# Four gated FFNs, windowed attention and retention, joined by layer norms

A Trainium2 kernel in raw Bass, and a series of changes to it. Each change is traced through the code, then its result is given.

The kernel takes 256 tokens through FFN, attention and retention layers with hand-placed semaphores. SP streams 173 weight slots of [128, 2048] through a ring of four. For each slot ScalarE writes a high part (`split_hi`, or `first_slot_hi` for slot 0) and VectorE the remainder (`split_lo`, or `first_slot_lo`), and TensorE forms each product with the weights from three matmuls over these parts and those of the activations. `hi_ready`, `lo_ready` and `slots_used` count slots and so order the ring, while further counters order the eight PSUM banks and the softmax, transpose and norm steps between engines. The FFN, attention and retention tensors share one SBUF region, and GpSimd issues the attention and retention constant loads and part of the norm arithmetic.

## The inputs

The reference program's inputs, by name, type and shape:

~~~text
x: float32 [1, 256, 1024]
ln_g: float32 [2, 3, 1024]
ln_b: float32 [2, 3, 1024]
ffn1_w_gate_up: float32 [2, 1024, 5632]
ffn1_w_down: float32 [2, 2816, 1024]
ffn2_w_gate_up: float32 [2, 1024, 5632]
ffn2_w_down: float32 [2, 2816, 1024]
attn_w_qkv: float32 [1, 1024, 1280]
attn_b_qkv: float32 [1, 1280]
attn_sinks: float32 [1, 16]
attn_w_o: float32 [1, 1024, 1024]
attn_b_o: float32 [1, 1024]
ret_w_qkvg: float32 [1, 1024, 6144]
ret_w_o: float32 [1, 2048, 1024]
~~~

## The kernel

This version passes the check below. Parts that the changes do not touch are left out, as marked.

~~~python
import concourse.bass as bass
from concourse import mybir
from contextlib import ExitStack
P = 128
D = 1024
SEQ = 256
NT = SEQ // P
KD = D // P
FFN = 2816
HC = 256
NCH = FFN // HC
KF = FFN // P
NH, NKV, DH = 16, 2, 64
NB = NH // 2
RH, RQ, RV = 4, 256, 512
SLOT = 2048
RING = 4
BANK = 512
ALPHA = (2.0 * 2) ** 0.25
LN_EPS, GN_EPS = 1e-5, 1e-6
FFN_SLOTS = 2 * NCH + KF // 2
ATT_SLOTS = 1 + 4 + 4
RET_SLOTS = 24 + 8
FFN_BASE = [0, FFN_SLOTS + ATT_SLOTS, 2 * FFN_SLOTS + ATT_SLOTS, 3 * FFN_SLOTS + ATT_SLOTS + RET_SLOTS]
ATT_BASE = FFN_SLOTS
RET_BASE = 3 * FFN_SLOTS + ATT_SLOTS
N_SLOTS = 4 * FFN_SLOTS + ATT_SLOTS + RET_SLOTS
FFN_NORM = [0, 2, 3, 5]
ATT_NORM, RET_NORM = 1, 4
N_NORMS = 6
END_SLOT = [FFN_SLOTS, ATT_BASE + ATT_SLOTS, FFN_BASE[1] + FFN_SLOTS, FFN_BASE[2] + FFN_SLOTS,
            RET_BASE + RET_SLOTS, N_SLOTS]
def trunk(nc, x, weights, norm_rows, norm_cols, att_cols, sinks, att_rows, ident_in, mask_in, rope_in, decay_in, out):
    f32 = mybir.dt.float32
    f32r = mybir.dt.float32r
    ALU = mybir.AluOpType
    ACT = mybir.ActivationFunctionType
    AX = mybir.AxisListType
    ctx = ExitStack()
    with ctx:
        def sb(name, shape, dt=f32, within=ctx):
            return within.enter_context(nc.sbuf_tensor(name, shape, dt))
        def sem(name):
            return ctx.enter_context(nc.semaphore(name))
# ... lines 45 to 63 left out
        def ffn_tensors(f):
            with ExitStack() as r:
                return [sb(f"{n}{f}", s, d, r) for n, s, d in (
                    ("hT_hi", [P, KF, SEQ], f32r), ("hT_lo", [P, KF, SEQ], f32r),
                    ("silu_gate", [P, NT, HC], f32), ("h_nat", [P, NT, HC], f32))]
        ffn_bufs = [ffn_tensors(f) for f in range(4)]
        with ExitStack() as r:
            oT_hi = sb("oT_hi", [P, NB, SEQ], f32r, r)
            oT_lo = sb("oT_lo", [P, NB, SEQ], f32r, r)
            q_nat = sb("q_nat", [P, NT, BANK], f32, r)
            qT = sb("qT", [P, NB, SEQ], f32, r)
            k_twice = sb("k_twice", [P, NT, NKV, 2, DH], f32, r)
            kT = sb("kT", [P, NKV, 2, SEQ], f32, r)
            v_nat = sb("v_nat", [P, NT, NKV * DH], f32, r)
            probs = sb("probs", [P, 3, 768], f32, r)
            pT1 = sb("pT1", [P, 2, 2, 4, P], f32, r)
            pT0 = sb("pT0", [P, 2, 4, P], f32, r)
            mask = sb("mask", [P, 2 * P], f32, r)
            bo_row = sb("bo_row", [P, D], f32, r)
            bv_row = sb("bv_row", [P, NKV * DH], f32, r)
            bq_col = sb("bq_col", [P, NB + NKV], f32, r)
            sink = sb("sink", [P, NB, 4], f32, r)
            neg_sink = sb("neg_sink", [P, NB, 4], f32, r)
            neg_peak = sb("neg_peak", [P, 3, 4], f32, r)
            sink_less = sb("sink_less", [P, 3, 4], f32, r)
            sink_exp = sb("sink_exp", [P, 3, 4], f32, r)
            sums = sb("sums", [P, 3, 4], f32, r)
            total = sb("total", [P, 3, 4], f32, r)
            inv = sb("inv", [P, 3, 4], f32, r)
        with ExitStack() as r:
            scT = sb("scT", [P, RH, 384], f32, r)
            rv = sb("rv", [P, NT, RV], f32, r)
            silu_g = sb("silu_g", [P, NT, RV], f32, r)
            y_nat = sb("y_nat", [P, NT, RV], f32, r)
            decay = sb("decay", [P, RH, 384], f32, r)
            rope = sb("rope", [P, NT, 2, P], f32, r)
            with ExitStack() as early:
                rqkT = sb("rqkT", [P, 16, SEQ], f32, early)
                by_cos = sb("by_cos", [P, BANK], f32, early)
                by_sin = sb("by_sin", [P, BANK], f32, early)
                rot = sb("rot", [P, NT, BANK], f32, early)
            gT_hi = sb("gT_hi", [P, 16, SEQ], f32r, r)
            gT_lo = sb("gT_lo", [P, 16, SEQ], f32r, r)
        ps = [ctx.enter_context(nc.psum_tensor(f"bank{b}", [P, BANK], f32)) for b in range(8)]
        Y = [[ps[4 + 2 * t + n] for n in range(2)] for t in range(NT)]
        first_raw = [sem(f"first_raw{i}") for i in range(3)]
        first_hi = sem("first_hi")
        first_lo = sem("first_lo")
        raw_loaded = [sem(f"raw_loaded{i}") for i in range(RING)]
        x_loaded = [sem(f"x_loaded{t}") for t in range(NT)]
        ident_loaded = sem("ident_loaded")
        cols_loaded = sem("cols_loaded")
        rows_loaded = sem("rows_loaded")
        att_consts = sem("att_consts")
        ret_consts = sem("ret_consts")
        hi_ready = sem("hi_ready")
        lo_ready = sem("lo_ready")
# ... lines 121 to 147 left out
        qT_psum = sem("qT_psum")
        qT_ready = sem("qT_ready")
        scores_ready = sem("scores_ready")
        soft_step = sem("soft_step")
        peaks_ready = sem("peaks_ready")
        exps_ready = sem("exps_ready")
        probs_ready = sem("probs_ready")
        pT_psum = sem("pT_psum")
        pT1_ready = sem("pT1_ready")
        pT0_ready = sem("pT0_ready")
        o_psum = sem("o_psum")
        oT_hi_ready = sem("oT_hi_ready")
        oT_ready = sem("oT_ready")
        rot_step = sem("rot_step")
        rot_ready = sem("rot_ready")
# ... lines 163 to 181 left out
        def used(s):
            return s + 1
        block = ctx.enter_context(nc.Block())
        @block.sync
        def _(sp):
            def load(s, i=0):
                if s >= RING:
                    sp.wait_ge(lo_ready, s - RING + 1 + RING * i)
                sp.dma_start(w_raw[:, s % RING, :], weights[bass.ds((s + RING * i) * P, P), :]).then_inc(raw_loaded[s % RING], 16)
            for k in range(4):
                at = slice(k * BANK, (k + 1) * BANK)
                sp.dma_start(w_raw[:, 0, at], weights[0:P, at]).then_inc(first_raw[k] if k < 3 else raw_loaded[0], 16)
            for s in range(1, RING):
                load(s)
# ... lines 196 to 208 left out
        def _(pe):
            def three(bank, hi, lo, whi, wlo, start, stop):
                nc.tensor.matmul(bank, hi, whi, start=start, stop=False)
                nc.tensor.matmul(bank, hi, wlo, start=False, stop=False)
                return nc.tensor.matmul(bank, lo, whi, start=False, stop=stop)
            def part(s, t, width, act_hi, act_lo, k, at, banks, start, stop, halves=None):
                tok = slice(t * P, (t + 1) * P)
                for n in halves or range(len(banks)):
                    w = slice(at * width + n * BANK, at * width + min(width, (n + 1) * BANK))
                    done = three(banks[n][:, 0:min(width, BANK)], act_hi[:, k, tok], act_lo[:, k, tok],
                                 w_hi[:, s % RING, w], w_lo[:, s % RING, w], start, stop)
                return done
            def wait_slot(s, i=0):
                pe.wait_ge(lo_ready, s + 1 + RING * i)
# ... lines 223 to 230 left out
            def norm_number(norm, t):
                return NT * (norm + 1) + t
            def opening(base, spec, norm):
                for t in range(NT):
                    number = norm_number(norm, t)
                    for j, (width, banks, parts) in enumerate(spec):
# ... lines 237 to 240 left out
                        if t == 0 and base + j > 0:
                            wait_slot(base + j)
                        for k0, first, last in parts:
                            if (j, k0) in ((0, 0), (0, 4), (1, 4)):
                                pe.wait_ge(xT_ready, 2 * number + 1 + k0 // 4)
                            for k in range(4):
                                if t == 0 and base + j == 0:
                                    pe.wait_ge(*((first_lo, k + 1) if k < 3 else (lo_ready, 1)))
                                done = part(base + j, t, width, xT_hi, xT_lo, k0 + k, k0 + k - parts[0][0], [banks[t]],
                                            first and k == 0, last and k == 3)
                        if t == 1:
                            done.then_inc(slots_used, 1)
            def closing(base, act_hi, act_lo, k0, norm):
                for t in range(NT):
                    for n in range(2):
                        for j in range(2):
                            if t == 0 and n == 0:
                                wait_slot(base + j)
                            if t == 1 and n == 1 and j == 1 and norm < N_NORMS - 1:
                                x_transposes(norm_number(norm, 0), 0, z)
                            for k in range(2):
                                done = part(base + j, t, D, act_hi, act_lo, k0 + 2 * j + k, k, Y[t], False,
                                            j == 1 and k == 1, halves=(n,))
                            if t == 1 and n == 1:
                                done.then_inc(slots_used, 1)
                        if (t, n) != (1, 1):
                            done.then_inc(y_ready, 1)
            def output_slot(s, act_hi, act_lo, k0, first):
                wait_slot(s)
                for t in range(NT):
                    for k in range(2):
                        done = part(s, t, D, act_hi, act_lo, k0 + k, k, Y[t], first and k == 0, False)
                done.then_inc(slots_used, 1)
            def half_chunk(s, half, banks, i=0):
                wait_slot(s, i)
                for t in range(NT):
                    for k in range(4):
                        done = part(s, t, BANK, xT_hi, xT_lo, 4 * half + k, k, [banks[t]],
                                    half == 0 and k == 0, half == 1 and k == 3)
                done.then_inc(slots_used, 1)
            def ffn(f):
                base = FFN_BASE[f]
# ... lines 283 to 313 left out
            def attention():
# ... lines 315 to 319 left out
                pe.wait_ge(kv_nat, NT)
                for g in range(NKV):
                    for t in range(NT):
                        done = nc.tensor.transpose(ps[0][:, (2 * g + t) * P:(2 * g + t + 1) * P],
                                                   k_twice[:, t, g, :, :].rearrange("p a b -> p (a b)"), ident[:])
                done.then_inc(kT_psum, 1)
                def q_transposes(n):
                    pe.wait_ge(q_nat_ready, n + 1)
                    for b in range(4):
                        for t in range(NT):
                            c = (2 * (b % 2) + t) * P
                            done = nc.tensor.transpose(ps[(2, 6)[n] + b // 2][:, c:c + P], q_nat[:, t, b * P:(b + 1) * P], ident[:])
                    done.then_inc(qT_psum, 1)
                def scores(b):
                    bank1, bank0 = ((ps[4], ps[5]), (ps[0], ps[1]))[b % 2]
                    if b == 0:
                        pe.wait_ge(kT_ready, 1)
                    if b % 4 == 0:
                        pe.wait_ge(qT_ready, b // 4 + 1)
                    if b >= 2:
                        pe.wait_ge(peaks_ready, b - 1)
                    g = b // 4
                    nc.tensor.matmul(bank1[:], qT[:, b, P:2 * P], kT[:, g, :, :].rearrange("p j k -> p (j k)"),
                                     start=True, stop=True)
                    nc.tensor.matmul(bank0[:, 0:2 * P], qT[:, b, 0:P], kT[:, g, :, 0:P],
                                     start=True, stop=True).then_inc(scores_ready, 1)
                def p_transposes(b):
                    pe.wait_ge(probs_ready, b + 1)
                    if b == 0:
                        pe.wait_ge(qT_ready, 1)
                    else:
                        pe.wait_ge(pT1_ready, b)
                        pe.wait_ge(pT0_ready, b)
                    for j in range(2):
                        for kb in range(2):
                            nc.tensor.transpose(ps[2][:, (2 * j + kb) * P:(2 * j + kb + 1) * P],
                                                probs[:, b % 3, j * 256 + kb * P:j * 256 + (kb + 1) * P], ident[:])
                    for j in range(2):
                        done = nc.tensor.transpose(ps[3][:, j * P:(j + 1) * P],
                                                   probs[:, b % 3, 512 + j * P:512 + (j + 1) * P], ident[:])
                    done.then_inc(pT_psum, 1)
                def values(g):
# ... lines 362 to 385 left out
                values(1)
                pe.wait_ge(oT_ready, 1)
                pe.wait_ge(peaks_ready, NB)
                for d in range(2):
                    output_slot(base + 5 + d, oT_hi, oT_lo, 2 * d, d == 0)
                pe.wait_ge(oT_ready, 2)
                closing(base + 7, oT_hi, oT_lo, 4, ATT_NORM)
            def retention():
# ... lines 394 to 415 left out
                def ret_values(h):
                    pe.wait_ge(scT_ready, RH)
                    pe.wait_ge(rv_ready, 2 * h + 2)
                    if h:
                        pe.wait_ge(yn_ready, 2 * h)
                    nc.tensor.matmul(ps[6][:], scT[:, h, 0:P], rv[:, 0, :], start=True, stop=True)
                    nc.tensor.matmul(ps[7][:], scT[:, h, P:2 * P], rv[:, 0, :], start=True, stop=False)
                    nc.tensor.matmul(ps[7][:], scT[:, h, 2 * P:3 * P], rv[:, 1, :], start=False, stop=True).then_inc(ry_psum, 1)
                def gated_transposes(h, banks):
                    pe.wait_ge(gated_ready, 2 * h + 2)
# ... lines 426 to 466 left out
                for d in range(6):
                    pe.wait_ge(gT_ready, RH - 1)
                    pe.wait_ge(yn_ready, 2 * RH)
                    output_slot(base + 24 + d, gT_hi, gT_lo, 2 * d, d == 0)
                    if d == 0:
                        gated_transposes(3, [ps[0], ps[1]])
                pe.wait_ge(gT_ready, RH)
                closing(base + 30, gT_hi, gT_lo, 12, RET_NORM)
            pe.wait_ge(ident_loaded, 16)
# ... lines 476 to 484 left out
        def _(act):
            def split_hi(s, i=0):
                if s >= N_SLOTS:
                    return
                act.wait_ge(raw_loaded[s % RING], 16 * (s // RING + 1) + 16 * i)
                if s >= RING:
                    act.wait_ge(slots_used, used(s - RING) + RING * i)
                nc.scalar.activation(w_hi[:, s % RING, :], w_raw[:, s % RING, :], ACT.Copy).then_inc(hi_ready, 1)
            def first_slot_hi(k):
                act.wait_ge(first_raw[k] if k < 3 else raw_loaded[0], 16)
                at = slice(k * BANK, (k + 1) * BANK)
                nc.scalar.activation(w_hi[:, 0, at], w_raw[:, 0, at], ACT.Copy).then_inc(first_hi if k < 3 else hi_ready, 1)
            def first_x_hi(t):
                act.wait_ge(xT_psum, 2 * t + 2)
                nc.scalar.activation(xT_hi[:, 4:8, t * P:(t + 1) * P], ps[2 + t][:].rearrange("p (k q) -> p k q", k=4),
                                     ACT.Copy).then_inc(xT_b_hi, 1)
# ... lines 501 to 511 left out
            def ffn(f):
                base = FFN_BASE[f]
                hT_hi, _, silu_gate, _ = ffn_bufs[f]
                def silu(c, i=0):
                    act.wait_ge(slots_used, used(base + 2 * c + 1) + RING * i)
                    if f or c:
                        act.wait_ge(h_ready, 2 * (NCH * f + c) + 4 * i)
                    for t in range(NT):
                        nc.scalar.activation(silu_gate[:, t, :], ps[2 * (c % 2) + t][:, 0:HC], ACT.Silu).then_inc(silu_ready, 1)
                def hidden_hi(c, bank, i=0):
                    act.wait_ge(hT_psum, NCH * f + c + 1 + 2 * i)
                    at = bass.ds(2 * c + 4 * i, 2) if not isinstance(i, int) else slice(2 * c, 2 * c + 2)
                    nc.scalar.activation(hT_hi[:, at, :], bank[:].rearrange("p (b q) -> p b q", b=2), ACT.Copy).then_inc(hT_hi_ready, 1)
# ... lines 525 to 546 left out
            def ending(norm):
                if norm == N_NORMS - 1:
                    return
                norm_hi(norm, 0)
                split_hi(END_SLOT[norm] + 2)
                norm_hi(norm, 1)
            def attention():
                base = ATT_BASE
                def q_copy(n):
                    act.wait_ge(slots_used, used(base + (2, 4)[n]))
                    if n:
                        act.wait_ge(qT_psum, 1)
                    for t in range(NT):
                        done = nc.scalar.activation(q_nat[:, t, :], ps[(2, 6)[n] + t][:], ACT.Copy)
                    done.then_inc(q_nat_ready, 1)
                def exps(b):
                    act.wait_ge(peaks_ready, b + 1)
                    for i, (c, w) in enumerate(((0, 256), (256, 256), (512, P), (640, P))):
                        nc.scalar.activation(probs[:, b % 3, c:c + w], probs[:, b % 3, c:c + w], ACT.Exp, scale=-1.0,
                                             bias=neg_peak[:, b % 3, i:i + 1], accum_out=sums[:, b % 3, i:i + 1])
                    nc.scalar.activation(sink_exp[:, b % 3, :], sink_less[:, b % 3, :], ACT.Exp).then_inc(exps_ready, 1)
                def pT1_copy(b):
                    act.wait_ge(pT_psum, b + 1)
                    if b == 4:
                        act.wait_ge(o_psum, 1)
                    nc.scalar.activation(pT1[:, :, :, b % 4, :].rearrange("p k j q -> p j k q"),
                                         ps[2][:].rearrange("p (j k q) -> p j k q", j=2, k=2), ACT.Copy).then_inc(pT1_ready, 1)
                def o_hi(g):
                    act.wait_ge(o_psum, g + 1)
                    for t in range(NT):
                        nc.scalar.activation(oT_hi[:, 4 * g:4 * g + 4, t * P:(t + 1) * P],
                                             ps[(7, 3)[g] - t][:].rearrange("p (b q) -> p b q", b=4), ACT.Copy).then_inc(oT_hi_ready, 1)
# ... lines 579 to 582 left out
                act.wait_ge(kz_ready, 1)
                act.wait_ge(att_consts, 16 * 5)
                for g in range(NKV):
                    for j in range(2):
                        rows = slice(j * DH, (j + 1) * DH)
                        done = nc.scalar.activation(kT[rows, g, j, :], ps[0][rows, g * SEQ:(g + 1) * SEQ], ACT.Identity,
                                                    bias=bq_col[rows, NB + g:NB + g + 1])
                done.then_inc(kT_ready, 1)
                split_hi(base + 5)
                exps(0)
                split_hi(base + 6)
                exps(1)
                q_copy(1)
                for b in range(NB):
                    if b + 2 < NB:
                        exps(b + 2)
                    pT1_copy(b)
                    if b == 0:
                        split_hi(base + 7)
                    if b == 2:
                        split_hi(base + 8)
                    if b == 5:
                        o_hi(0)
                o_hi(1)
                split_hi(base + 9)
                split_hi(base + 10)
                ending(ATT_NORM)
            def retention():
                base = RET_BASE
                def rqk_copy(c):
                    act.wait_ge(rqkT_psum, c + 1)
                    for half in range(2):
                        done = nc.scalar.activation(rqkT[:, 4 * c + 2 * half:4 * c + 2 * half + 2, :],
                                                    ps[4 + half][:].rearrange("p (b q) -> p b q", b=2), ACT.Copy)
                    done.then_inc(rqkT_ready, 1)
                def v_copy(h):
                    act.wait_ge(slots_used, used(base + 9 + 4 * h))
                    if h:
                        act.wait_ge(ry_psum, h)
                    for t in range(NT):
                        nc.scalar.activation(rv[:, t, :], ps[t][:], ACT.Copy).then_inc(rv_ready, 1)
                def silu_of_g(h):
                    act.wait_ge(slots_used, used(base + 11 + 4 * h))
                    if h:
                        act.wait_ge(gated_ready, 2 * h)
                    for t in range(NT):
                        nc.scalar.activation(silu_g[:, t, :], ps[2 + t][:], ACT.Silu).then_inc(silu_g_ready, 1)
                def gated_hi(h, banks):
                    act.wait_ge(gT_psum, h + 1)
                    for half in range(2):
                        nc.scalar.activation(gT_hi[:, 4 * h + 2 * half:4 * h + 2 * half + 2, :],
                                             banks[half][:].rearrange("p (b q) -> p b q", b=2), ACT.Copy).then_inc(gT_hi_ready, 1)
                for s in (3, 4, 5, 6):
                    split_hi(base + s)
                rqk_copy(0)
                split_hi(base + 7)
                rqk_copy(1)
                split_hi(base + 8)
                split_hi(base + 9)
                rqk_copy(2)
                split_hi(base + 10)
                split_hi(base + 11)
                rqk_copy(3)
                for h in range(RH):
                    split_hi(base + 12 + 4 * h)
                    v_copy(h)
                    split_hi(base + 13 + 4 * h)
                    split_hi(base + 14 + 4 * h)
                    silu_of_g(h)
                    split_hi(base + 15 + 4 * h)
                    gated_hi(h, [ps[4], ps[5]] if h < RH - 1 else [ps[0], ps[1]])
                for s in range(28, RET_SLOTS + 2):
                    split_hi(base + s)
                ending(RET_NORM)
            act.dma_start(x_nat[:, 0, :], x[0:P, :]).then_inc(x_loaded[0], 16)
            act.dma_start(ident[:], ident_in).then_inc(ident_loaded, 16)
            act.dma_start(x_nat[:, 1, :], x[P:2 * P, :]).then_inc(x_loaded[1], 16)
            first_slot_hi(0)
# ... lines 661 to 673 left out
        def _(dve):
            def split_lo(s, i=0):
                if s >= N_SLOTS:
                    return
                dve.wait_ge(hi_ready, s + 1 + RING * i)
                nc.vector.tensor_tensor(w_lo[:, s % RING, :], w_raw[:, s % RING, :], w_hi[:, s % RING, :],
                                        ALU.subtract).then_inc(lo_ready, 1)
            def first_slot_lo(k):
                dve.wait_ge(first_hi if k < 3 else hi_ready, min(k, 2) + 1 if k < 3 else 1)
                at = slice(k * BANK, (k + 1) * BANK)
                nc.vector.tensor_tensor(w_lo[:, 0, at], w_raw[:, 0, at], w_hi[:, 0, at],
                                        ALU.subtract).then_inc(first_lo if k < 3 else lo_ready, 1)
            def x_parts(number, t, source_a, source_b):
                tok = slice(t * P, (t + 1) * P)
                nc.vector.tensor_copy(xT_hi[:, 0:4, tok], source_a).then_inc(xT_a_hi, 1)
                dve.wait_ge(xT_a_hi, number + 1)
                nc.vector.tensor_tensor(xT_lo[:, 0:4, tok], source_a, xT_hi[:, 0:4, tok], ALU.subtract).then_inc(xT_ready, 1)
                dve.wait_ge(xT_b_hi, number + 1)
                nc.vector.tensor_tensor(xT_lo[:, 4:8, tok], source_b, xT_hi[:, 4:8, tok], ALU.subtract).then_inc(xT_ready, 1)
            def first_x(t):
                dve.wait_ge(xT_psum, 2 * t + 1)
                x_parts(t, t, *(ps[2 * half + t][:].rearrange("p (k q) -> p k q", k=4) for half in range(2)))
            def norm_sum(norm, t, n):
                index = NT * norm + t
                if (t, n) == (1, 1):
                    dve.wait_ge(slots_used, END_SLOT[norm])
                else:
                    dve.wait_ge(y_ready, 3 * norm + 2 * t + n + 1)
# ... lines 702 to 712 left out
            def norm_moments(norm, t):
                dve.wait_ge(sums_ready, 4 * (NT * norm + t) + 4)
                nc.vector.bn_aggr(moments[:, t, :], stats[:, t, :, :].rearrange("p a b -> p (a b)")).then_inc(stats_ready, 1)
            def norm_apply(norm, t):
                dve.wait_ge(rstd_ready, NT * norm + t + 1)
                for n in range(2):
                    half = slice(n * BANK, (n + 1) * BANK)
                    nc.vector.tensor_scalar(z[:, t, half], z[:, t, half], moments[:, t, 0:1], rstd[:, t, :],
                                            ALU.subtract, ALU.mult).then_inc(xhat_ready, 1)
# ... lines 722 to 732 left out
            def ending(norm):
                if norm == N_NORMS - 1:
                    return
                for n in range(2):
                    norm_sum(norm, 0, n)
                norm_moments(norm, 0)
                norm_apply(norm, 0)
                norm_sum(norm, 1, 0)
                norm_parts(norm, 0)
                norm_sum(norm, 1, 1)
                norm_moments(norm, 1)
                split_lo(END_SLOT[norm] + 2)
                norm_apply(norm, 1)
                norm_parts(norm, 1)
# ... lines 747 to 774 left out
                def hidden_lo(c, bank, i=0):
                    dve.wait_ge(hT_hi_ready, NCH * f + c + 1 + 2 * i)
                    at = bass.ds(2 * c + 4 * i, 2) if not isinstance(i, int) else slice(2 * c, 2 * c + 2)
                    nc.vector.tensor_tensor(hT_lo[:, at, :], bank[:].rearrange("p (b q) -> p b q", b=2), hT_hi[:, at, :],
                                            ALU.subtract).then_inc(hT_ready, 1)
# ... lines 780 to 801 left out
            def attention():
                base = ATT_BASE
                step = [0]
                def link(instruction):
                    step[0] += 1
                    instruction.then_inc(soft_step, 1)
                    dve.wait_ge(soft_step, step[0])
                def q_scaled(n):
                    dve.wait_ge(qT_psum, n + 1)
                    for b in range(4):
                        done = nc.vector.tensor_scalar(qT[:, 4 * n + b, :], ps[(2, 6)[n] + b // 2][:, (b % 2) * SEQ:(b % 2 + 1) * SEQ],
                                                       bq_col[:, 4 * n + b:4 * n + b + 1], -DH ** -0.5, ALU.add, ALU.mult)
                    done.then_inc(qT_ready, 1)
                def peaks(b):
                    bank1, bank0 = ((ps[4], ps[5]), (ps[0], ps[1]))[b % 2]
                    dve.wait_ge(scores_ready, b + 1)
                    if b >= 3:
                        dve.wait_ge(pT_psum, b - 2)
                    p1 = probs[:, b % 3, 0:512].rearrange("p (j k) -> p j k", j=2)
                    p0 = probs[:, b % 3, 512:768].rearrange("p (j k) -> p j k", j=2)
                    for j in range(2):
                        nc.vector.tensor_tensor_reduce(out=p1[:, j, :], in0=bank1[:, j * 256:(j + 1) * 256], in1=mask[:],
                                                       scale=1.0, scalar=neg_sink[:, b, j:j + 1], op0=ALU.add, op1=ALU.min,
                                                       accum_out=neg_peak[:, b % 3, j:j + 1])
                    for j in range(2):
                        done = nc.vector.tensor_tensor_reduce(out=p0[:, j, :], in0=bank0[:, j * P:(j + 1) * P],
                                                              in1=mask[:, P:2 * P], scale=1.0,
                                                              scalar=neg_sink[:, b, 2 + j:3 + j], op0=ALU.add, op1=ALU.min,
                                                              accum_out=neg_peak[:, b % 3, 2 + j:3 + j])
                    link(done)
                    nc.vector.tensor_tensor(sink_less[:, b % 3, :], neg_peak[:, b % 3, :], neg_sink[:, b, :],
                                            ALU.subtract).then_inc(peaks_ready, 1)
# ... lines 834 to 841 left out
                def pT0_copy(b):
                    dve.wait_ge(pT_psum, b + 1)
                    if b == 4:
                        dve.wait_ge(o_psum, 1)
                    nc.vector.tensor_copy(pT0[:, :, b % 4, :], ps[3][:, 0:256].rearrange("p (j q) -> p j q", j=2)).then_inc(pT0_ready, 1)
                def o_lo(g):
                    for t in range(NT):
                        dve.wait_ge(oT_hi_ready, 2 * g + t + 1)
                        at = (slice(None), slice(4 * g, 4 * g + 4), slice(t * P, (t + 1) * P))
                        done = nc.vector.tensor_tensor(oT_lo[at], ps[(7, 3)[g] - t][:].rearrange("p (b q) -> p b q", b=4),
                                                       oT_hi[at], ALU.subtract)
                    done.then_inc(oT_ready, 1)
                nc.vector.memset(kT[:], 0.0).then_inc(kz_ready, 1)
                split_lo(base + 3)
                dve.wait_ge(att_consts, 16 * 5)
                link(nc.vector.tensor_scalar(neg_sink[:], sink[:], -1.0, None, ALU.mult))
                dve.wait_ge(slots_used, used(base))
                for t in range(NT):
                    for j in range(2):
                        nc.vector.tensor_copy(k_twice[:, t, :, j, :], ps[t][:, 0:P].rearrange("p (g d) -> p g d", g=NKV))
                    nc.vector.tensor_tensor(v_nat[:, t, :], ps[t][:, P:2 * P], bv_row[:], ALU.add).then_inc(kv_nat, 1)
                split_lo(base + 4)
                q_scaled(0)
# ... lines 865 to 891 left out
            def retention():
                base = RET_BASE
                step = [0]
                def turn(c):
                    dve.wait_ge(slots_used, used(base + 2 * c + 1))
                    if c:
                        dve.wait_ge(rqkT_psum, c)
                    for t in range(NT):
                        halves = ps[2 * (c % 2) + t][:].rearrange("p (h f) -> p h f", f=P)
                        cos, sin = (rope[:, t, j:j + 1, :].broadcast_to([P, 4, P]) for j in range(2))
                        if c or t:
                            dve.wait_ge(rot_ready, 2 * c + t)
                        nc.vector.tensor_tensor(by_cos[:].rearrange("p (h f) -> p h f", f=P), halves, cos, ALU.mult)
                        nc.vector.tensor_tensor(by_sin[:].rearrange("p (h f) -> p h f", f=P), halves, sin,
                                                ALU.mult).then_inc(rot_step, 1)
                        c4, s4, r4 = (a.rearrange("p (h e f) -> p h e f", h=2, e=2) for a in (by_cos[:], by_sin[:], rot[:, t, :]))
                        dve.wait_ge(rot_step, step[0] + 1)
                        nc.vector.tensor_tensor(r4[:, :, 0, :], c4[:, :, 0, :], s4[:, :, 1, :], ALU.subtract).then_inc(rot_step, 1)
                        nc.vector.tensor_tensor(r4[:, :, 1, :], s4[:, :, 0, :], c4[:, :, 1, :], ALU.add).then_inc(rot_ready, 1)
                        step[0] += 2
                def decayed(h):
                    dve.wait_ge(scT_psum, h + 1)
                    nc.vector.tensor_tensor(scT[:, h, :], ps[6 + h % 2][:, 0:384], decay[:, h, :], ALU.mult).then_inc(scT_ready, 1)
                def group_stats(h):
                    dve.wait_ge(ry_psum, h + 1)
# ... lines 917 to 928 left out
                def gated(h):
                    for t in range(NT):
                        dve.wait_ge(silu_g_ready, 2 * h + t + 1)
                        dve.wait_ge(yn_ready, 2 * h + t + 1)
                        nc.vector.tensor_tensor(y_nat[:, t, :], y_nat[:, t, :], silu_g[:, t, :], ALU.mult).then_inc(gated_ready, 1)
                def gated_lo(h, banks):
                    for half in range(2):
                        dve.wait_ge(gT_hi_ready, 2 * h + half + 1)
                        at = slice(4 * h + 2 * half, 4 * h + 2 * half + 2)
                        done = nc.vector.tensor_tensor(gT_lo[:, at, :], banks[half][:].rearrange("p (b q) -> p b q", b=2),
                                                       gT_hi[:, at, :], ALU.subtract)
                    done.then_inc(gT_ready, 1)
                split_lo(base + 3)
                split_lo(base + 4)
                dve.wait_ge(ret_consts, 32)
                turn(0)
                split_lo(base + 5)
                split_lo(base + 6)
                turn(1)
                split_lo(base + 7)
                split_lo(base + 8)
# ... lines 950 to 983 left out
        def _(pool):
            def rows_for(norm):
                for j, row in enumerate((gain_row, bias_row)):
                    pool.dma_start(row[:], norm_rows[j, norm:norm + 1, :].broadcast_to([P, D])).then_inc(rows_loaded, 16)
            def reciprocal_roots(norm):
                for t in range(NT):
                    index = NT * norm + t
                    pool.wait_ge(stats_ready, index + 1)
                    nc.gpsimd.tensor_tensor(rstd[:, t, :], moments[:, t, 1:2], eps_pow[:, 0:1], ALU.add).then_inc(var_ready, 1)
                    pool.wait_ge(var_ready, index + 1)
                    nc.gpsimd.tensor_tensor(rstd[:, t, :], rstd[:, t, :], eps_pow[:, 2:3], ALU.pow).then_inc(rstd_ready, 1)
            def residual(norm):
                pool.wait_ge(rows_loaded, 32 * (norm + 1))
                for t in range(NT):
                    index = NT * norm + t
                    pool.wait_ge(xhat_ready, 2 * index + 2)
                    nc.gpsimd.tensor_tensor(x_nat[:, t, :], z[:, t, :], gain_row[:], ALU.mult).then_inc(x_scaled, 1)
                    pool.wait_ge(x_scaled, index + 1)
                    nc.gpsimd.tensor_tensor(x_nat[:, t, :], x_nat[:, t, :], bias_row[:], ALU.add).then_inc(xnat_ready, 1)
            def norm_of(norm, loads=None):
                reciprocal_roots(norm)
                if loads:
                    pool.wait_ge(slots_used, END_SLOT[norm])
                    loads()
                if norm < N_NORMS - 1:
                    residual(norm)
                    pool.wait_ge(xnat_ready, NT * (norm + 1))
                    rows_for(norm + 1)
            def attention_constants():
                pool.dma_start(mask[:], mask_in).then_inc(att_consts, 16)
                pool.dma_start(bq_col[:], att_cols).then_inc(att_consts, 16)
                pool.dma_start(sink[:], sinks).then_inc(att_consts, 16)
                pool.dma_start(bv_row[:], att_rows[0:1, D:D + NKV * DH].broadcast_to([P, NKV * DH])).then_inc(att_consts, 16)
                pool.dma_start(bo_row[:], att_rows[0:1, 0:D].broadcast_to([P, D])).then_inc(att_consts, 16)
            def retention_constants():
                pool.dma_start(rope[:], rope_in).then_inc(ret_consts, 16)
                pool.dma_start(decay[:], decay_in).then_inc(ret_consts, 16)
            nc.gpsimd.memset(eps_pow[:, 0:1], LN_EPS)
            nc.gpsimd.memset(eps_pow[:, 1:2], GN_EPS)
            nc.gpsimd.memset(eps_pow[:, 2:3], -0.5).then_inc(eps_ready, 1)
            pool.wait_ge(eps_ready, 1)
            rows_for(0)
            norm_of(0, attention_constants)
            norm_of(1)
            norm_of(2)
            norm_of(3, retention_constants)
            for h in range(RH):
                for t in range(NT):
                    index = NT * h + t
                    pool.wait_ge(gn_stats_ready, index + 1)
                    nc.gpsimd.tensor_tensor(gn_rstd[:, t, :], gn_moments[:, t, 1:2], eps_pow[:, 1:2], ALU.add).then_inc(gn_var, 1)
                    pool.wait_ge(gn_var, index + 1)
                    nc.gpsimd.tensor_tensor(gn_rstd[:, t, :], gn_rstd[:, t, :], eps_pow[:, 2:3], ALU.pow).then_inc(gn_rstd_ready, 1)
            norm_of(4)
            norm_of(5)
def pack_slots(w, columns):
    import numpy as np
    k = w.shape[0] // P
    blocks = w.reshape(k, P, -1)[:, :, columns]
    per_slot = SLOT // len(columns)
    assert k % per_slot == 0
    return np.transpose(blocks.reshape(k // per_slot, per_slot, P, len(columns)), (0, 2, 1, 3)).reshape(-1, P, SLOT)
def kernel(x, ln_g, ln_b, ffn1_w_gate_up, ffn1_w_down, ffn2_w_gate_up, ffn2_w_down,
           attn_w_qkv, attn_b_qkv, attn_sinks, attn_w_o, attn_b_o, ret_w_qkvg, ret_w_o):
    import numpy as np
    import concourse.bacc as bacc
    from concourse.bass_utils import run_bass_kernel_spmd
    slots = []
    def add_ffn(w_gate_up, w_down):
        for c in range(NCH):
            at = np.arange(c * HC, (c + 1) * HC)
            slots.append(pack_slots(w_gate_up, np.concatenate([at, FFN + at])))
        slots.append(pack_slots(w_down, np.arange(D)))
# ... lines 1057 to 1069 left out
    assert weights.shape[0] == N_SLOTS * P
    norm_rows = np.stack([ln_g.reshape(N_NORMS, D), ln_b.reshape(N_NORMS, D)])
    norm_cols = np.transpose(norm_rows.reshape(2, N_NORMS, KD, P), (3, 0, 1, 2))
    b = attn_b_qkv[0]
    bias_q = b[:D].reshape(NB, P)
    bias_k = b[D:D + NKV * DH].reshape(NKV, 1, DH)
    att_cols = np.concatenate([bias_q, np.repeat(bias_k, 2, axis=1).reshape(NKV, P)]).T
    pairs = attn_sinks[0].reshape(NB, 2)
    sinks = np.broadcast_to(np.concatenate([pairs, pairs], axis=1)[None], (P, NB, 4))
    att_rows = np.concatenate([attn_b_o[0], b[D + NKV * DH:]])[None]
    f = np.float32
    row, col = np.arange(P)[:, None], np.arange(P)[None, :]
    ident = np.eye(P, dtype=f)
    mask = np.concatenate([np.where(col > row, 0.0, 1e30), np.where(col <= row, 0.0, 1e30)], axis=1).astype(f)
    freqs = (f(1.0) / (f(10000.0) ** np.linspace(0.0, 1.0, P, dtype=f))).astype(f)
    angle = (np.arange(SEQ, dtype=f)[:, None] * freqs[None, :]).astype(np.float64)
    rope = np.stack([np.cos(angle), np.sin(angle)], axis=1).astype(f).reshape(NT, P, 2, P).transpose(1, 0, 2, 3)
    gamma = 1.0 - 2.0 ** (-5.0 - np.arange(RH))
    ahead = np.concatenate([col - row, col + P - row, col - row], axis=1)
    decay = np.where(ahead >= 0, gamma[:, None, None] ** np.maximum(ahead, 0), 0.0) * RQ ** -0.5
    decay = decay.transpose(1, 0, 2).astype(f)
    arrays = {"x": x.reshape(SEQ, D), "weights": weights, "norm_rows": norm_rows, "norm_cols": norm_cols,
              "att_cols": att_cols, "sinks": sinks, "att_rows": att_rows, "ident_in": ident, "mask_in": mask,
              "rope_in": rope, "decay_in": decay}
    arrays = {n: np.ascontiguousarray(a) for n, a in arrays.items()}
    nc = bacc.Bacc("TRN2", target_bir_lowering=False, num_devices=1)
    f32 = mybir.dt.float32
    handles = {n: nc.dram_tensor(n, a.shape, f32, kind="ExternalInput").ap() for n, a in arrays.items()}
    out = nc.dram_tensor("out", (SEQ, D), f32, kind="ExternalOutput").ap()
# ... lines 1099 to 1102 left out
~~~

## The check

Each version is built for the chip and then run in the instruction-level simulator with its race detector on. The run must end, and the outputs must be finite and agree with the reference within bounds. A version can fail by a data race (a PSUM bank conflict among them), a semaphore race, a deadlock, NaN or inf, wrong values, a read of memory that it has not written, or a refusal by the build. The simulator fills memory that was never written with NaN and refuses most reads of bytes that still belong to an earlier tile.

## Change 1, to the kernel above

~~~diff
--- before.py
+++ after.py
@@ -938,9 +938,9 @@
                         done = nc.vector.tensor_tensor(gT_lo[:, at, :], banks[half][:].rearrange("p (b q) -> p b q", b=2),
                                                        gT_hi[:, at, :], ALU.subtract)
                     done.then_inc(gT_ready, 1)
+                dve.wait_ge(ret_consts, 32)
                 split_lo(base + 3)
                 split_lo(base + 4)
-                dve.wait_ge(ret_consts, 32)
                 turn(0)
                 split_lo(base + 5)
                 split_lo(base + 6)
@@ -1000,33 +1000,29 @@
                     nc.gpsimd.tensor_tensor(x_nat[:, t, :], z[:, t, :], gain_row[:], ALU.mult).then_inc(x_scaled, 1)
                     pool.wait_ge(x_scaled, index + 1)
                     nc.gpsimd.tensor_tensor(x_nat[:, t, :], x_nat[:, t, :], bias_row[:], ALU.add).then_inc(xnat_ready, 1)
-            def norm_of(norm, loads=None):
+            def norm_of(norm):
                 reciprocal_roots(norm)
-                if loads:
-                    pool.wait_ge(slots_used, END_SLOT[norm])
-                    loads()
                 if norm < N_NORMS - 1:
                     residual(norm)
                     pool.wait_ge(xnat_ready, NT * (norm + 1))
                     rows_for(norm + 1)
-            def attention_constants():
-                pool.dma_start(mask[:], mask_in).then_inc(att_consts, 16)
-                pool.dma_start(bq_col[:], att_cols).then_inc(att_consts, 16)
-                pool.dma_start(sink[:], sinks).then_inc(att_consts, 16)
-                pool.dma_start(bv_row[:], att_rows[0:1, D:D + NKV * DH].broadcast_to([P, NKV * DH])).then_inc(att_consts, 16)
-                pool.dma_start(bo_row[:], att_rows[0:1, 0:D].broadcast_to([P, D])).then_inc(att_consts, 16)
-            def retention_constants():
-                pool.dma_start(rope[:], rope_in).then_inc(ret_consts, 16)
-                pool.dma_start(decay[:], decay_in).then_inc(ret_consts, 16)
             nc.gpsimd.memset(eps_pow[:, 0:1], LN_EPS)
             nc.gpsimd.memset(eps_pow[:, 1:2], GN_EPS)
             nc.gpsimd.memset(eps_pow[:, 2:3], -0.5).then_inc(eps_ready, 1)
             pool.wait_ge(eps_ready, 1)
             rows_for(0)
-            norm_of(0, attention_constants)
-            norm_of(1)
-            norm_of(2)
-            norm_of(3, retention_constants)
+            norm_of(0)
+            pool.wait_ge(slots_used, END_SLOT[0])
+            pool.dma_start(mask[:], mask_in).then_inc(att_consts, 16)
+            pool.dma_start(bq_col[:], att_cols).then_inc(att_consts, 16)
+            pool.dma_start(sink[:], sinks).then_inc(att_consts, 16)
+            pool.dma_start(bo_row[:], att_rows[0:1, 0:D].broadcast_to([P, D])).then_inc(att_consts, 16)
+            pool.dma_start(bv_row[:], att_rows[0:1, D:D + NKV * DH].broadcast_to([P, NKV * DH])).then_inc(att_consts, 16)
+            for norm in (1, 2, 3):
+                norm_of(norm)
+            pool.wait_ge(slots_used, END_SLOT[3])
+            pool.dma_start(rope[:], rope_in).then_inc(ret_consts, 16)
+            pool.dma_start(decay[:], decay_in).then_inc(ret_consts, 16)
             for h in range(RH):
                 for t in range(NT):
                     index = NT * h + t
@@ -1034,8 +1030,8 @@
                     nc.gpsimd.tensor_tensor(gn_rstd[:, t, :], gn_moments[:, t, 1:2], eps_pow[:, 1:2], ALU.add).then_inc(gn_var, 1)
                     pool.wait_ge(gn_var, index + 1)
                     nc.gpsimd.tensor_tensor(gn_rstd[:, t, :], gn_rstd[:, t, :], eps_pow[:, 2:3], ALU.pow).then_inc(gn_rstd_ready, 1)
-            norm_of(4)
-            norm_of(5)
+            for norm in (4, 5):
+                norm_of(norm)
 def pack_slots(w, columns):
     import numpy as np
     k = w.shape[0] // P
~~~

The constant loads on `pool` move out of `norm_of` to after `norm_of(0)` and `norm_of(3)`, the `bo_row` and `bv_row` loads swap, and `retention` waits on `ret_consts` before its first two `split_lo` calls. Two things are to be checked: whether the `ret_consts` wait can be met without `split_lo(base + 3)` and `split_lo(base + 4)`, and whether the loads still follow the last use of the memory they overwrite.

`END_SLOT[3]` is 3 * 33 + 9 = 108, which is also `RET_BASE`. `rope` and `decay` are loaded after `norm_of(3)` and a wait for `slots_used` 108. VectorE has itself waited for 108 in `norm_sum(3, 1, 1)`, inside `ending(3)`. There `norm_apply` also brings `xhat_ready` to the 16 that `residual(3)` needs. `ending(3)` splits `base + 2`, so it stands ahead of `base + 3`. Nothing on the way to `ret_consts` 32 uses slot `base + 3` or `base + 4`, so the wait is met.

`decay` and `rope` lie 18,432 to 26,624 bytes into the shared region, over `hT_hi` and `hT_lo`, which TensorE reads in `closing`. The Trainium skill's page on TensorE states that matmuls complete in program order, so count 108 covers every such read. The attention constants begin 57,344 bytes in, above the FFN set's 49,152, and still follow the wait for 33. The swapped loads leave the total at 80, and both readers wait for `16 * 5`.

Verdict: it passes the check.

Result: the version passed the check.

## Change 2, to the kernel above

~~~diff
--- before.py
+++ after.py
@@ -588,23 +588,29 @@
                         done = nc.scalar.activation(kT[rows, g, j, :], ps[0][rows, g * SEQ:(g + 1) * SEQ], ACT.Identity,
                                                     bias=bq_col[rows, NB + g:NB + g + 1])
                 done.then_inc(kT_ready, 1)
-                split_hi(base + 5)
+                split_hi(base + 6)
                 exps(0)
-                split_hi(base + 6)
                 exps(1)
+                exps(2)
                 q_copy(1)
-                for b in range(NB):
-                    if b + 2 < NB:
-                        exps(b + 2)
-                    pT1_copy(b)
-                    if b == 0:
-                        split_hi(base + 7)
-                    if b == 2:
-                        split_hi(base + 8)
-                    if b == 5:
-                        o_hi(0)
+                pT1_copy(0)
+                exps(3)
+                pT1_copy(1)
+                pT1_copy(2)
+                exps(4)
+                pT1_copy(3)
+                exps(5)
+                o_hi(0)
+                exps(6)
+                pT1_copy(4)
+                exps(7)
+                pT1_copy(5)
+                split_hi(base + 7)
+                pT1_copy(6)
+                split_hi(base + 8)
+                pT1_copy(7)
+                split_hi(base + 9)
                 o_hi(1)
-                split_hi(base + 9)
                 split_hi(base + 10)
                 ending(ATT_NORM)
             def retention():
@@ -647,10 +653,12 @@
                     split_hi(base + 12 + 4 * h)
                     v_copy(h)
                     split_hi(base + 13 + 4 * h)
+                    if h:
+                        gated_hi(h - 1, [ps[4], ps[5]])
                     split_hi(base + 14 + 4 * h)
                     silu_of_g(h)
                     split_hi(base + 15 + 4 * h)
-                    gated_hi(h, [ps[4], ps[5]] if h < RH - 1 else [ps[0], ps[1]])
+                gated_hi(RH - 1, [ps[0], ps[1]])
                 for s in range(28, RET_SLOTS + 2):
                     split_hi(base + s)
                 ending(RET_NORM)
~~~

ScalarE's sequence of `split_hi`, `exps`, `pT1_copy` and `o_hi` in `attention` is rewritten, and in `retention` each `gated_hi` but the last moves into the next head's iteration. Two things are to be checked: whether ScalarE still splits every slot exactly once and in the order `split_lo` counts through `hi_ready`, and whether `peaks_ready` can reach 3 for `exps(2)` before `q_copy(1)` has run.

`base` is 33. The old sequence splits `base + 5` to `base + 10`; the new one starts at `base + 6`, so slot 38 is never split. `hi_ready` gains one per split slot: 38 from slots 0 to 37, then 39 from `split_hi(base + 6)`. `split_lo(38)` passes on that 39 and subtracts `w_hi[:, 2, :]`, which still holds slot 34. This second fault is not what stops the run. `split_lo(39)` waits for 40, and the next increment is `split_hi(base + 7)`.

`exps(2)` waits for `peaks_ready` 3. The waits in `scores(2)` and `peaks(2)` ask for `peaks_ready` 1 and `scores_ready` 3, neither of them from `q_copy(1)`. But `split_hi(base + 7)` stands behind `exps(2)` to `exps(7)`.

With `peaks(2)` behind `split_lo(39)`, ScalarE waits in `exps(2)` for VectorE, VectorE waits for `hi_ready` 40, and that increment is behind `exps(2)`. Even with all eight `peaks` ahead, `hi_ready` can reach at most 172, and the last `split_lo` needs 173.

Verdict: it deadlocks.

Result: the version deadlocked.

~~~text
DeadlockException: Deadlock detected!
simulate(): machine quiescent with 54 timeline(s) still parked — deadlock:
  core 0 I-4151: parked on DeviceAcquire { device: Engine { engine: Activation, component: WAIT_STAGE }, role: OTHER, parts: DeviceParts { mask: 65535, mode: 0 } }
  core 0 I-4151: parked on SemWait { wait: SyncWait { sync_type: semaphore, id: 149, ant_name: Some("peaks_ready"), wait_mode: sem_ge_imm, wait_value: Some(3), wait_reg: None }, receive_overhead_ns: 8 }
  core 0 I-4152: parked on DeviceAcquire { device: Engine { engine: Activation, component: WAIT_STAGE }, role: OTHER, parts: DeviceParts { mask: 65535, mode: 0 } }
  core 0 I-4153: parked on DeviceAcquire { device: Engine { engine: Activation, component: WAIT_STAGE }, role: OTHER, parts: DeviceParts { mask: 65535, mode: 0 } }
[cut]
~~~

## Change 3, on top of change 1

~~~diff
--- before.py
+++ after.py
@@ -325,6 +325,8 @@
                 done.then_inc(kT_psum, 1)
                 def q_transposes(n):
                     pe.wait_ge(q_nat_ready, n + 1)
+                    if n:
+                        pe.wait_ge(qT_ready, 1)
                     for b in range(4):
                         for t in range(NT):
                             c = (2 * (b % 2) + t) * P
~~~

`q_transposes(1)` now waits for `qT_ready` to reach 1, after its wait on `q_nat_ready` and before its transposes into `ps[6]` and `ps[7]`. Two things are to be checked: whether `q_scaled(0)` can run without anything that TensorE issues after `q_transposes(1)`, and whether `q_copy(1)` has finished reading `ps[6]` and `ps[7]` when the transposes overwrite them.

`q_nat_ready` reaches 2 through `q_copy(1)`, which itself waits for `slots_used` at `used(base + 4)` = 38 and for `qT_psum` 1. The 38th used slot is `base + 4` = 37, and `wait_slot(37)` holds TensorE until `lo_ready` is 38, so `split_lo(base + 4)` has completed. On VectorE the next call is `q_scaled(0)`, and its only wait is `qT_psum` 1. When TensorE arrives at the new line, everything `q_scaled(0)` asks for has already happened. It can raise `qT_ready` to 1 with nothing further from TensorE.

`q_copy(1)` reads `ps[6]` for `t` = 0 and `ps[7]` for `t` = 1, and `done.then_inc(q_nat_ready, 1)` sits on the second activation. ScalarE's queue is strict FIFO, and an increment attached to an instruction fires on its completion. The wait for `q_nat_ready` at `n + 1` = 2 still stands before the transposes, so both reads are over when `ps[6]` and `ps[7]` are written. The new wait removes no order.

Verdict: it passes the check.

Result: the version passed the check.
